# A change to a kernel

A Trainium2 kernel in Tile for eight cores. Each change is traced through the code before it is run; then its result is given, and at the end why.

## The inputs

From the reference program:

~~~python
D_MODEL = 2048
BATCH = 1
SEQ = 256
DEPTH = 1
GRID_W = 64
CTX_LEN = 256
EPS = 1e-6
N_MOD = 6
DN_HEADS = 8
DN_DK = 128
DN_DV = 128
DN_CONV = 5
DN_CHUNK = 64
MLA_HEADS = 8
MLA_Q_RANK = 512
MLA_KV_RANK = 256
MLA_NOPE = 128
MLA_ROPE = 64
MLA_V = 128
MLA_SCALE = (MLA_NOPE + MLA_ROPE) ** -0.5
Q_BLOCK = 128
ROPE_BASE = 10000.0
FN_GROUPS = 4
FN_GROUP_W = 256
N_BRANCH = 3
BRANCH_W = DN_HEADS * DN_DV
FF_HIDDEN = ((8 * D_MODEL + 3 * 256 - 1) // (3 * 256)) * 256
DN_QKV_W = DN_HEADS * (2 * DN_DK + DN_DV)
DN_Z_W = DN_HEADS * DN_DV
FN_W = FN_GROUPS * FN_GROUP_W
IN_SPLITS = (DN_QKV_W, DN_Z_W, 2 * DN_HEADS, 2 * DN_HEADS, MLA_Q_RANK, MLA_KV_RANK, MLA_ROPE, FN_W, N_BRANCH * D_MODEL)
N_IN = sum(IN_SPLITS)
kernel_name = "hybrid_dit_deltanet_fnet_mla"
_drawn_inputs = setup_float32
def setup_float32(seed: int = 0) -> dict:
    key = jax.random.key(0)
    ks = jax.random.split(key, 20)
    f32 = jnp.float32
    nrm = lambda k, shape, scale: jax.random.normal(k, shape, f32) * scale
    dt = jnp.exp(jax.random.uniform(ks[10], (DEPTH, 2, DN_HEADS), f32, minval=math.log(1e-3), maxval=math.log(1e-1)))
    return {
        "x": nrm(ks[0], (BATCH, SEQ, D_MODEL), 1.0),
        "c": nrm(ks[1], (BATCH, D_MODEL), 1.0),
        "ctx": nrm(ks[2], (BATCH, CTX_LEN, D_MODEL), 1.0),
        "c_ctx": nrm(ks[3], (D_MODEL,), 1.0),
        "w_ada": nrm(ks[4], (DEPTH, D_MODEL, N_MOD * D_MODEL), 0.5 * D_MODEL ** -0.5),
        "b_ada": nrm(ks[5], (DEPTH, N_MOD * D_MODEL), 0.02),
        "norm_g": 1.0 + nrm(ks[6], (DEPTH, 4, D_MODEL), 0.05),
        "w_in": nrm(ks[7], (DEPTH, D_MODEL, N_IN), D_MODEL ** -0.5),
        "dn_conv": nrm(ks[8], (DEPTH, DN_CONV, DN_QKV_W), DN_CONV ** -0.5),
        "dn_a_log": jnp.log(jax.random.uniform(ks[9], (DEPTH, 2, DN_HEADS), f32, minval=1.0, maxval=16.0)),
        "dn_dt_bias": dt + jnp.log(-jnp.expm1(-dt)),
        "dn_norm_g": 1.0 + nrm(ks[11], (DEPTH, DN_DV), 0.05),
        "mla_q_norm_g": 1.0 + nrm(ks[12], (DEPTH, MLA_Q_RANK), 0.05),
        "mla_kv_norm_g": 1.0 + nrm(ks[13], (DEPTH, MLA_KV_RANK), 0.05),
        "w_uq": nrm(ks[14], (DEPTH, MLA_Q_RANK, MLA_HEADS * (MLA_NOPE + MLA_ROPE)), MLA_Q_RANK ** -0.5),
        "w_ukv": nrm(ks[15], (DEPTH, MLA_KV_RANK, MLA_HEADS * (MLA_NOPE + MLA_V)), MLA_KV_RANK ** -0.5),
        "w_branch": nrm(ks[16], (DEPTH, N_BRANCH, BRANCH_W, D_MODEL), BRANCH_W ** -0.5),
        "w_out": nrm(ks[17], (DEPTH, D_MODEL, D_MODEL), D_MODEL ** -0.5),
        "w_ffn_in": nrm(ks[18], (DEPTH, D_MODEL, 2 * FF_HIDDEN), D_MODEL ** -0.5),
        "w_ffn_out": nrm(ks[19], (DEPTH, FF_HIDDEN, D_MODEL), FF_HIDDEN ** -0.5),
    }
def setup_float32(seed=0):
    import zlib
    import numpy as np
    out = dict(_drawn_inputs(seed))
    spreads = {}
    factors = {'dn_norm_g': 5.722, 'mla_q_norm_g': 8.0, 'mla_kv_norm_g': 8.0}
    for name, (base, spread) in spreads.items():
        noise = np.random.default_rng([zlib.crc32(name.encode()), seed]).standard_normal(out[name].shape)
        drawn = base * np.exp(spread * noise) if base else spread * noise
        out[name] = __import__('jax').numpy.asarray(drawn.astype(out[name].dtype))
    for name, factor in factors.items():
        out[name] = (out[name] * factor).astype(out[name].dtype)
    return out
def setup_inputs():
    return {k: jnp.asarray(v).astype(jnp.bfloat16) for k, v in setup_float32(0).items()}
~~~

## The kernel

This version passes the check below. Parts that the changes do not touch are left out, as marked.

~~~python
import math
import ml_dtypes
import numpy as np
import concourse.bass as bass
from concourse import mybir
BF = mybir.dt.bfloat16
F32 = mybir.dt.float32
AF = mybir.ActivationFunctionType
ALU = mybir.AluOpType
# ... lines 10 to 18 stand in the diff
    ident = np.eye(128)
    ones = np.ones((128, 128))
    tri = [(J <= I) * 1.0, (J >= I) * 1.0]
    mstrict = [np.where(J < I, 0.0, NEG), np.where(J > I, 0.0, NEG)]
# ... lines 23 to 59 left out
    mq = np.zeros((128, 8))
    mkv = np.zeros((128, 8))
    for r in range(8):
        for p in range(MS):
            j = MS * r + p
            if 32 <= j < 544:
                mq[p, r] = 1.0
            if 544 <= j < 800:
                mkv[p, r] = 1.0
    parts = [("ident", ident), ("ones", ones), ("tri", np.concatenate(tri, 1)), ("ms", np.concatenate(mstrict, 1)),
             ("mi", np.concatenate(mincl, 1)), ("krs", krs), ("dup", dup), ("mq", mq), ("mkv", mkv),
# ... lines 71 to 87 left out
def kernel(tc, ins, outs):
    nc = tc.nc
    allc, off, dw_np, sel_np = _consts()
    c_dram = nc.inline_tensor(allc, name="c_all")
    dw_dram = nc.inline_tensor(dw_np, name="c_dw")
# ... lines 93 to 100 stand in the diff
    with tc.sbuf_pool(name="wp", bufs=1) as wp, tc.sbuf_pool(name="sb", bufs=1) as sb, \
            tc.psum_pool(name="ps", bufs=3) as pp, \
            tc.manual_schedule(engines={ET.SP, ET.PE, ET.DVE, ET.Activation, ET.Pool}):
        def psD(shape, dt=F32, name="pd"):
            return pp.tile(shape, dt, name=name, tag="d", bufs=3)
        def psM(shape, dt=F32, name="pm"):
            return pp.tile(shape, dt, name=name, tag="m", bufs=2)
        def psF(shape, dt=F32, name="pf"):
            return pp.tile(shape, dt, name=name, tag="f", bufs=2)
        def st(shape, dt=BF, name="t", tag=None, bufs=1):
            return sb.tile(shape, dt, name=name, tag=tag or name, bufs=bufs)
        OVB, OVC, OVD, OVE = 53248, 69632, 94208, 110592
        def ov(shape, name, off, dt=BF):
            return wp.tile(shape, dt, name=name, offset=off)
# ... lines 115 to 120 left out
        misc = ov([MS, 8, 512], "misc", OVE)
        ccx = [tc.collective(replica_groups=GRP, shared_outs=[ssa[:], hTt[0][:], hTt[1][:], misc[:]], sems=4)]
        cch = [ccx[0].__enter__()]
        def bcast(i, dst, src):
            cc = cch[0]
            n = cc.remote_dma_broadcast_einops(dst, src, remote_sem=cc.sems[i], repeat="R p f -> S p R f")
            cc.wait_inc(cc.sems[i], n, acquire=[dst])
# ... lines 128 to 134 left out
        wuq = ov([MS, 6, 256], "wuq", 143360)
        wkv = st([MS, 3, 256], name="wkv")
        gqk = st([MS, 9], name="gqk")
        G.memset(wuq[:], 0.0)
        G.memset(wkv[:], 0.0)
        G.memset(gqk[:], 0.0)
        stage = st([128, 128], name="stage")
        V.memset(stage[:], 0.0)
        cstg = st([32, 128], name="cstg")
        const = st([128, NC], name="const")
        def cst(n, a=0, b=None):
            o, w = off[n]
# ... lines 147 to 156 stand in the diff
        for t in range(2):
            A.dma_start(out=stage[32 + 4 * t:36 + 4 * t, :], in_=ins["norm_g"][0][:, bass.ds(pida * 256 + t * 128, 128)])
        for j in range(3):
            A.dma_start(out=stage[108 + 5 * j:113 + 5 * j, :], in_=ins["dn_conv"][0][:, bass.ds(pida * 128 + j * 1024, 128)])
        A.dma_start(out=stage[123:124, :], in_=ins["dn_norm_g"][:, :])
        ada01 = [ov([128, 16, 256], f"ada{s}", OVB + 8192 * s) for s in range(2)]
        def ada_src(s, k0, k1):
            return ins["w_ada"][0][k0 * 128:k1 * 128, bass.ds(pid * 256 + s * 2048, 256)].rearrange("(k p) c -> p k c", p=128)
# ... lines 165 to 167 left out
        win = ins["w_in"][0]
        def gate(dst, src):
            G.tensor_copy(dst, src)
        def wload(name, c0, n, o, ksplit=1, after=None):
            w = ov([128, 16, n], name, o)
            if after is not None:
                gate(w[0:1, 0:1, 0:2], after)
            kk = 16 // ksplit
            for q in range(ksplit):
                nc.sync.dma_start(out=w[:, q * kk:(q + 1) * kk, :],
                                  in_=win[q * kk * 128:(q + 1) * kk * 128, bass.ds(c0, n)].rearrange("(k p) c -> p k c", p=128))
            return w
        w_misc = wload("w_misc", 4096 + pid * MS, MS, 0)
        w_k = wload("w_k", pid * 128 + 1024, 128, 7552)
        epst = st([128, 1], F32, name="epst")
        V.memset(epst[:], EPS)
        lsc = st([128, 1], F32, name="lsc")
        V.memset(lsc[:], math.log((128 + 64) ** -0.5))
        lqs = st([128, 1], F32, name="lqs")
        V.memset(lqs[:], math.log(128 ** -0.5))
        l2c = st([128, 1], F32, name="l2c")
        V.memset(l2c[:], math.log(2.0))
        zero = st([128, 1], F32, name="zero")
        V.memset(zero[:], 0.0)
        one = st([128, 1], F32, name="one")
# ... lines 193 to 195 left out
        ident, ones = cst("ident"), cst("ones")
        def rs_ln(tmp, in_, n):
            A.activation(tmp, in_, AF.Ln, bias=epst[0:tmp.shape[0], :], scale=1.0 / n)
        def rs_exp(out, tmp, bias=None, scale=-0.5):
            A.activation(out, tmp, AF.Exp, bias=zero[0:tmp.shape[0], :] if bias is None else bias[0:tmp.shape[0], :], scale=scale)
        def rsqrt(out, in_, n, tmp, bias=None):
            rs_ln(tmp, in_, n)
            rs_exp(out, tmp, bias)
        def sg1(out, in_):
            A.activation(out, in_, AF.Exp, scale=-1.0)
        def sg2(t):
            A.activation(t, t, AF.Ln, bias=one[0:t.shape[0], :])
        def sg3(out, t):
            A.activation(out, t, AF.Exp, scale=-1.0)
# ... lines 210 to 213 left out
        def warm(n):
            wt = pp.tile([128, 256], F32, name="wt", tag="o", bufs=1)
            for _ in range(n):
                T.matmul(wt[:], lhsT=ident, rhs=const[:, 0:256], start=True, stop=True)
        cnt = [0]
        def evac(out, in_):
            cnt[0] += 1
            if cnt[0] % 2:
                A.copy(out, in_)
            else:
                V.tensor_copy(out, in_)
        for i in range(4):
            junk = st([128, 256], name="junk", tag="junk", bufs=2)
            V.scalar_tensor_tensor(junk[:], in0=xc[:, i, :], scalar=1.0, in1=xc[:, i, :], op0=ALU.mult, op1=ALU.mult, accum_out=ss[:, i:i + 1])
        bcast(0, ssa[:], ss[:])
        xsl = {l: ov([128, 2, 4, 128], f"xsl{l}", 122880 + 2048 * (l - 1)) for l in (1, 2)}
        for l in (1, 2):
            G.memset(xsl[l][:], 0.0)
        cps = psM([128, 32], BF, name="cps")
        T.transpose(cps[:], cstg[:], ident[0:32, 0:32])
# ... lines 234 to 237 left out
        sst = st([128, 4], F32, name="sst")
        V.tensor_reduce(sst[:], ssa[:].rearrange("p r f -> p f r"), axis=mybir.AxisListType.X, op=ALU.add)
        r0 = st([128, 4], F32, name="r0")
        r0t = st([128, 4], F32, name="r0t")
        rsqrt(r0[:], sst[:], 2048, r0t[:])
        sc = st([128, 32], name="sc")
        V.tensor_tensor(sc[:], cv[:], sgc[:], op=ALU.mult)
        scv = sc[:].rearrange("p (a k) -> p k a", a=2)
        hsrc = ov([128, 2, 512], "hsrc", OVC + 20480)
        xsn = ov([128, 4, 256], "xsn", OVC + 22528)
# ... lines 248 to 257 stand in the diff
        T.transpose(vps[:], stage[:], ident)
        V.tensor_copy(vec[:], vps[:])
        mps = psM([128, 2, 2, 2], name="mps")
# ... lines 261 to 267 left out
        smod = st([128, 2, 2], F32, name="smod")
        amod = st([128, 2, 2], F32, name="amod")
        ex = lambda ap: ap.unsqueeze(2).to_broadcast([128, 2, 2])
        V.tensor_tensor(smod[:], mps[:, 0], ex(bv[:, 0]), op=ALU.add)
# ... lines 272 to 280 stand in the diff
        selba = st([32, 4], name="selba")
        nc.sync.dma_start(out=selba[:], in_=sel_dram[bass.ds(pid * 32, 32), :])
        alog = st([128, 2], name="alog")
        dtb = st([128, 2], name="dtb")
        nc.sync.dma_start(out=alog[:], in_=ins["dn_a_log"][0][:, bass.ds(pid, 1)].rearrange("d o -> (d o)").partition_broadcast(128))
        nc.sync.dma_start(out=dtb[:], in_=ins["dn_dt_bias"][0][:, bass.ds(pid, 1)].rearrange("d o -> (d o)").partition_broadcast(128))
        w_v = wload("w_v", pid * 128 + 2048, 128, 11648)
# ... lines 288 to 290 left out
        misc_s = st([MS, 512], name="misc_s")
        mp = psM([MS, 512], name="mp")
# ... lines 293 to 298 left out
        A.activation(accs[1][:], kp[:].rearrange("p (a t) -> p a t", a=2), AF.Copy, scale=vec[:, 115:116])
        A.copy(misc_s[:], mp[:])
        bcast(3, misc[:], misc_s[:])
        w_z = wload("w_z", pid * 128 + 3072, 128, 15744, after=misc_s[0:1, 0:2])
        gate(const[0:1, NE1:NE1 + 2], misc_s[0:1, 0:2])
        nc.sync.dma_start(out=const[:, NE1:], in_=c_dram[:, NE1:])
        uq = ins["w_uq"][0]
        ukv = ins["w_ukv"][0]
        uqc, ukc = bass.ds(pid * 192, 192), bass.ds(pid * 256, 256)
        gq, gkv = ins["mla_q_norm_g"][0], ins["mla_kv_norm_g"][0]
# ... lines 309 to 311 left out
        D(out=gqk[:, 1:5], in_=gq[76:508].rearrange("(r p) -> p r", p=MS))
# ... lines 313 to 317 left out
        D(out=wuq[:, 1:5, 0:192], in_=uq[76:508, uqc].rearrange("(r p) c -> p r c", p=MS))
# ... lines 319 to 322 left out
        w_u = wload("w_u", (pid // 2) * 256 + 4960, 256, 19840, ksplit=2)
        dwt = st([128, 2, 2, 128], name="dwt")
        D(out=dwt[:], in_=dw_dram[bass.ds((pid % 2) * 128, 128), :].rearrange("p (a b c) -> p a b c", a=2, b=2))
# ... lines 326 to 387 left out
        def totok(src, dst, ev):
            tp = psD([128, 4, 128], BF, name="tp2")
            for c in range(4):
                T.transpose(tp[:, c, :], src[:, c * 128:(c + 1) * 128], ident)
            ev(dst[:], tp[:])
        ktok = ov([128, 4, 128], "ktok", 118784)
        vtok = ov([128, 4, 128], "vtok", 119808)
        yfm = st([128, 2, 256], name="yfm")
# ... lines 396 to 398 left out
        def dma_wfi(half, *qs, after=None):
            c0, n = (0, 384) if half == 0 else (384, 320)
            for q in qs:
                t_ = wfi[half, q] = ov([128, 2, 2, n], f"wfi{half}{q}", 3072 * q if half == 0 else 24576 + 2560 * q)
                if after is not None:
                    gate(t_[0:1, 0, 0, 0:2], after)
                for gu in range(2):
                    D(out=t_[:, :, gu, :], in_=ins["w_ffn_in"][0][q * 256:(q + 1) * 256, bass.ds(pid * 704 + gu * 5632 + c0, n)].rearrange("(k p) c -> p k c", p=128))
# ... lines 407 to 409 left out
        def mms(ps, n, fn, cost=1.0):
            for i in range(n):
                l_, r_ = fn(i)
                T.matmul(ps, lhsT=l_, rhs=r_, start=i == 0, stop=i == n - 1)
                yield cost
        dq, qv = [], []
        def later(*fns):
            dq.extend(fns)
# ... lines 418 to 421 left out
        def gates(b, tt, split=None):
            gp = psF([128, 2, 128], name="gp")
            for ct in range(2):
                yield from mms(gp[:, ct, :], 16, lambda i: (w_g[b][:, KO[i], ct * 128:(ct + 1) * 128], hT(KO[i], 256 + tt * 128, 384 + tt * 128)), 0.5)
            gt_ = st([128, 2, 128], F32, name="gt", tag="gt", bufs=2)
            sg1(gt_[:], gp[:])
            later(lambda: sg2(gt_[:]), lambda: sg3(tg[:, b, :, TK(tt)], gt_[:]))
        fmv = st([128, 4, 2], F32, name="fmv")
# ... lines 430 to 436 stand in the diff
            Pb = ps([128, 2, 128], name="Pb")
            for ct in range(2):
                def op(r):
                    src = ydn_a[:, r, TK(tt)] if b == 0 else yfm_a[:, r, (b - 1) * 256 + tt * 128:(b - 1) * 256 + tt * 128 + 128]
                    return wb[b][:, r, ct * 128:(ct + 1) * 128], src
                yield from mms(Pb[:, ct, :], 8, op, 0.5)
            flush()
            mm_ = st([128, 2, 128], F32, name="mm", tag="kB", bufs=4)
# ... lines 445 to 447 left out
            elif b == 2:
                V.tensor_tensor(acc2[tt][:], acc2[tt][:], mm_[:], op=ALU.add)
            else:
                mo = st([128, 2, 128], name=f"mo{tt}")
# ... lines 452 to 458 stand in the diff
                G.tensor_scalar(wuq[:, r, 0:192], wuq[:, r, 0:192], gqk[:, r:r + 1], None, op0=ALU.mult)
            for r in range(3):
                G.tensor_scalar(wkv[:, r, :], wkv[:, r, :], gqk[:, 6 + r:7 + r], None, op0=ALU.mult)
            for blk in range(4):
                sblk, sgn = (blk + 1, -1.0) if blk in (0, 2) else (blk - 1, 1.0)
                G.tensor_scalar(wuq[:, :, 192 + blk * 16:208 + blk * 16], wuq[:, :, 128 + sblk * 16:144 + sblk * 16], sgn, None, op0=ALU.mult)
        state = {}
        sta = [st([128, 8, 3], F32, name=f"sta{t}") for t in range(2)]
        def enter_y():
            nonlocal yfm_a, ydn_a
            yfm_a = ov([128, 8, 512], "yfm_a", OVE)
# ... lines 470 to 476 stand in the diff
        def filler():
            krp = psM([128, 512], name="krp")
            T.matmul(krp[:], lhsT=cst("krs")[0:MS], rhs=misc[:, 7, :], start=True, stop=True)
            krm = st([128, 512], name="krm")
            V.tensor_tensor(krm[:], krp[:], cst("cs"), op=ALU.mult)
            yield 2
            zp = psM([128, 256], name="zp")
            yield from mms(zp[:], 16, lambda i: (w_z[:, KO[i], :], hT(KO[i], 256, 512)))
            zsg = st([128, 256], F32, name="zsg")
            sg1(zsg[:], zp[:])
            later(lambda: sg2(zsg[:]), lambda: sg3(zsg[:], zsg[:]),
# ... lines 488 to 504 stand in the diff
            U = st([128, 2, 256], name="U")
            def u_mm(t, ps):
                up = ps([128, 256], name="up")
                yield from mms(up[:], 16, lambda i: (hT(KO[i], 256 + t * 128, 384 + t * 128), w_u[:, KO[i], :]))
                evac(U[:, t, :], up[:])
            yield from u_mm(0, psM)
            krp2 = psM([128, 512], name="krp2")
            T.matmul(krp2[:], lhsT=cst("dup"), rhs=krm[:], start=True, stop=True)
            krr = st([128, 512], name="krr")
            A.copy(krr[:], krp2[:])
            yield 2
            yield from u_mm(1, psF)
            flush()
            yield from m2(0, psM([128, 2, 2], name="m2p"))
            ada_load(2)
            ada_load(3)
            later(lambda: V.tensor_tensor(fmv[:, 0, :], m2s[:, 0, :], gv[:, 1], op=ALU.mult),
                  lambda: V.tensor_copy(fmv[:, 1, :], m2s[:, 1, :]))
            qps = psM([128, 2, 256], name="qps")
            for m in range(2):
                yield from mms(qps[:, m, :], 6, lambda r: (wuq[:, r, m * 128:(m + 1) * 128], misc[:, r, 256:512]))
# ... lines 526 to 530 left out
            yield from mms(knp[:], 3, lambda r: (wkv[:, r, 0:128], misc[:, 5 + r, :]), 2)
            flush()
            kn = ov([128, 512], "kn", OVC + 23552)
            V.tensor_tensor(kn[:], knp[:], rk[:], op=ALU.mult)
            vps2 = psM([128, 4, 128], name="vps2")
            for t in range(4):
# ... lines 537 to 547 stand in the diff
                qs = TK(qt)
                sp = psM([128, 512], name="sp")
                T.matmul(sp[:], lhsT=qn[:, qs], rhs=kn[:], start=True, stop=False)
                yield 2
                T.matmul(sp[:], lhsT=qr[:, qs], rhs=krr[:], start=False, stop=True)
                yield 2
                nmx = st([128, 1], F32, name="nmx", tag="nmx", bufs=2)
                V.tensor_reduce(nmx[:], sp[:], axis=mybir.AxisListType.X, op=ALU.max, negate=True)
                pe_ = st([128, 512], name="pe_", tag="kB", bufs=4)
                sm = st([128, 1], F32, name="sm", tag="sm", bufs=2)
                ri = st([128, 1], F32, name="ri", tag="ri", bufs=2)
                pn[qt] = st([128, 512], name="pn", tag="kB", bufs=4)
                later(lambda: A.activation(pe_[:], sp[:], AF.Exp, bias=nmx[:], accum_out=sm[:]),
                      lambda: (V.reciprocal(ri[:], sm[:]), V.tensor_scalar(pn[qt][:], pe_[:], ri[:], None, op0=ALU.mult)))
            pts = {}
            def ptr(qt):
                ptp = psM([128, 4, 128], BF, name="ptp")
                for t in range(4):
                    T.transpose(ptp[:, t, :], pn[qt][:, t * 128:(t + 1) * 128], ident)
                    yield 0.5
                pts[qt] = st([128, 4, 128], name="pt", tag="pt", bufs=2)
                evac(pts[qt][:], ptp[:])
            def pv(qt):
                ap_ = psM([128, 128], name="ap_")
                yield from mms(ap_[:], 4, lambda t: (va[:, t, :], pts[qt][:, t, :]), 0.5)
                evac(yfm[:, 1, qt * 128:qt * 128 + 128], ap_[:])
            dl = cst("dl").rearrange("p (l f) -> p l f", l=2)
            V1 = ov([128, 2, 512], "V1", OVC + 16384)
            def fp_mm(w_):
                fp = psF([128, 512], name="fp")
                yield from mms(fp[:], 2, lambda t: (U[:, t, w_ * 128:(w_ + 1) * 128], dl[:, t, :]), 2)
                A.copy(V1[:, w_, :], fp[:])
            yield from soft(0)
            yield from fp_mm(0)
            yield from soft(1)
            yield from fp_mm(1)
            yield from row_mm(0)
            yield from ptr(0)
# ... lines 586 to 588 left out
            yield from ptr(1)
            yield from pv(0)
            fy = psM([128, 256], name="fy")
            yield from mms(fy[:], 4, lambda i: (dwt[:, i // 2, i % 2, :], V1[:, i // 2, (i % 2) * 256:(i % 2) * 256 + 256]))
            evac(yfm[:, 0, :], fy[:])
            yield from pv(1)
            enter_y()
            yield from g1
            yield from gates(2, 0)
            yield from gates(0, 0)
            yield from merge(1, 0, psM)
            yield from merge(2, 0, psM)
            state["m"] = 1
            yield 0
            yield from m2(2, psM([128, 2, 2], name="m2q"))
            V.scalar_tensor_tensor(fmv[:, 2, :], in0=m2s[:, 2, :], scalar=1.0, in1=gv[:, 2], op0=ALU.add, op1=ALU.mult)
            V.tensor_tensor(fmv[:, 3, :], m2s[:, 3, :], gv[:, 3], op=ALU.mult)
            row_dg(1)
            yield from gates(1, 1)
            yield from row_mm(1)
            state["g"] = 1
            yield 0
            yield from gates(2, 1)
            dma_wfi(1, 1, 2, 3, 4, after=stt[0][0:1, 0:2])
            yield from gates(0, 1)
            state["h"] = 1
            yield 0
# ... lines 616 to 641 stand in the diff
        fq = filler()
        def fill(n, side=2):
            if qv:
                qv.pop(0)()
# ... lines 646 to 655 left out
            tap(1, t)
        qps_[0] = psF([128, 256], name="qp")
        proj(qps_[0][:], w_q, KO, True, True, 256)
        qps_[2] = psF([128, 512], name="qp2")
# ... lines 660 to 667 stand in the diff
            T.matmul(rb[:], lhsT=ident, rhs=cst("ms", d * 128, d * 128 + 128).unsqueeze(1).to_broadcast([128, 4, 128]), start=True, stop=False)
            rbs.append(rb)
        ea = st([128, 2], F32, name="ea")
        A.activation(ea[:], alog[:], AF.Exp)
# ... lines 672 to 677 left out
        bps = psD([128, 4, 4], name="bps")
# ... lines 679 to 685 left out
        V.tensor_tensor(y8[:, :, 2:4], bps[:, :, 2:4], dtb[:].unsqueeze(1).to_broadcast([128, 4, 2]), op=ALU.add)
        V.scalar_tensor_tensor(ab[:], in0=y8[:], scalar=-1.0, in1=y8[:], op0=ALU.mult, op1=ALU.max)
        A.activation(ab[:], ab[:], AF.Exp, scale=-1.0)
        A.activation(ab[:], ab[:], AF.Ln, bias=one[:])
        spx[1] = psM([128, 512], name="sp_")
        T.matmul(spx[1][:], lhsT=ones, rhs=sq[:], start=True, stop=True)
# ... lines 692 to 694 left out
        rs_ln(nrms[1][:], spx[1][:], 1.0)
# ... lines 696 to 699 left out
        V.scalar_tensor_tensor(sp8[:], in0=y8[:], scalar=0.0, in1=ab[:], op0=ALU.max, op1=ALU.add)
        gbf = st([128, 4, 2], name="gbf")
        V.scalar_tensor_tensor(gbf[:], in0=sp8[:, :, 2:4], scalar=-1.0, in1=ea[:].unsqueeze(1).to_broadcast([128, 4, 2]), op0=ALU.mult, op1=ALU.mult)
# ... lines 703 to 708 left out
        TT = ov([128, 2, 4, 128], "TT", OVC + 12288)
# ... lines 710 to 748 left out
        for d in range(2):
            fill(4 if not d else 6)
            tp = psD([128, 4, 128], BF, name="tp3")
# ... lines 752 to 766 left out
        def xsl_get(l):
            if l not in xsl:
                xsl[l] = ov([128, 2, 4, 128], f"xsl{l}", 11648 + 2048 * ((l - 3) % 2))
                G.memset(xsl[l][:], 0.0)
# ... lines 771 to 776 left out
        def vtail():
            totok(act[2], vtok, A.copy)
            tokmul(Vb, vtok, beta)
        qv.extend([lambda: tap0(2, A), lambda: (tap(2, 1), sigA(0)), lambda: (tap(2, 3), sigB(0)), lambda: (tap(2, 0), sigC(0)),
# ... lines 781 to 783 left out
        def cols(ap, s, par):
            return ap.rearrange("p c (n two s) -> p (c n) two s", two=2, s=s)[:, :, par, :]
        def cols1(ap, s, par):
            return ap.rearrange("p (n two s) -> p n two s", two=2, s=s)[:, :, par, :]
        QKT = ov([128, 2, 2, 128], "QKT", 120832)
        qTe = ov([128, 2, 2, 128], "qTe", 121856)
        e2 = st([128, 2, 2, 128], name="e2", tag="kA", bufs=4)
        eg = st([128, 2, 2, 128], name="eg", tag="kA", bufs=4)
        for l in range(1, 7):
            s = 1 << l
            xs = xsl_get(l)
            for d in range(2):
                src, dst = d, 1 - d
                xp = psD([128, 4, 64], name="xp")
                for c in range(4):
                    T.matmul(xp[:, c, :], lhsT=AT[:, d, c, :], rhs=cols1(Tm[:, d, c, :], s, src), start=True, stop=True)
                V.tensor_tensor(xs[:, d].rearrange("p c (n two s) -> p c n two s", two=2, s=s)[:, :, :, src, :], xp[:].rearrange("p c (n s) -> p c n s", s=s),
                                lvm[:, l - 1, d, :].rearrange("p (n s) -> p n s", s=s).unsqueeze(1).to_broadcast([128, 4, 64 // s, s]), op=ALU.mult)
                fill(FL)
            for d in range(2):
                src, dst = d, 1 - d
                if l < 6:
                    tq = psD([128, 4, 64], name="tq")
                    if not d:
                        T.matmul(tq[:].rearrange("p c i -> p (c i)"), lhsT=ident, rhs=cols(Tm[:, d], s, src), start=True, stop=False)
                    for c in range(4):
                        T.matmul(tq[:, c, :], lhsT=TT[:, d, c, :], rhs=cols1(xs[:, d, c, :], s, src), start=d == 1, stop=d == 1 or c == 3)
                    o_, i_ = cols(Tm[:, d], s, src), tq[:].rearrange("p c (n s) -> p (c n) s", s=s)
                    if d:
                        V.tensor_tensor(o_, o_, i_, op=ALU.add)
# ... lines 814 to 823 stand in the diff
                    fill(2)
                for b in (1, 2, 0):
                    wb[b] = ov([128, 8, 256], f"wb{b}", 122880 + 4096 * b)
                    D(out=wb[b][:], in_=ins["w_branch"][0][b][:, bass.ds(pid * 256, 256)].rearrange("(k p) c -> p k c", p=128))
                qT = nrm[0]
                rb2 = psD([128, 2, 2, 128], name="rb2")
                for d in range(2):
                    tri = cst("tri", d * 128, d * 128 + 128)
                    for c in range(2):
                        gl = gbf[:, 2 + c, d:d + 1].to_broadcast([128, 128])
                        T.matmul(rb2[:, d, c, :], lhsT=gl, rhs=tri, start=True, stop=False)
                        T.matmul(rb2[:, d, c, :], lhsT=tri, rhs=gng[:, 2 + c, d:d + 1].to_broadcast([128, 128]), start=False, stop=False)
                        T.matmul(rb2[:, d, c, :], lhsT=ident, rhs=cst("mi", d * 128, d * 128 + 128), start=False, stop=True)
                qv.append(lambda rb2=rb2: A.activation(e2[:], rb2[:], AF.Exp))
            if l == 5:
                while qv:
                    fill(2)
                qg = psD([128, 2, 128], name="qg")
# ... lines 842 to 844 left out
                qv.append(lambda qg=qg: V.tensor_tensor(QKT[:], e2[:], qg[:].unsqueeze(1).to_broadcast([128, 2, 2, 128]), op=ALU.mult))
# ... lines 846 to 848 left out
        for d in range(2):
            wps = psD([128, 4, 128], name="wps")
            for c in range(4):
                T.matmul(wps[:, c, :], lhsT=Kb[:, c, d, :], rhs=TT[:, d, c, :], start=True, stop=True)
            if d:
                V.tensor_scalar(nwT[:, d], wps[:], -1.0, None, op0=ALU.mult)
            else:
                A.activation(nwT[:, d], wps[:], AF.Copy, scale=-1.0)
        fill(4)
        rbg = psD([128, 2, 2, 128], name="rbg")
        for d in range(2):
            for c in range(2):
                gl = gbf[:, 2 + c, d:d + 1].to_broadcast([128, 128])
# ... lines 862 to 868 stand in the diff
        T.matmul(opt[:].rearrange("p c t -> p (c t)"), lhsT=ident, rhs=zb[:], start=True, stop=False)
        S = [None, None]
        order = ((0, 1, 2, 3), (1, 0, 3, 2))
        nacc = [0, 0]
        for step in range(4):
            vns = []
            for d in range(2):
                c = order[d][step]
                vp = psD([128, 128], name="vp")
                T.matmul(vp[:], lhsT=TT[:, d, c, :], rhs=Vb[:, c, d, :], start=True, stop=step == 0)
                if step:
                    T.matmul(vp[:], lhsT=nwT[:, d, c, :], rhs=S[d][:], start=False, stop=True)
                vn = st([128, 128], name="vn", tag="vn", bufs=4)
                if d:
                    A.copy(vn[:], vp[:])
# ... lines 884 to 887 left out
            for d in range(2):
                c = order[d][step]
                vn = vns[d]
                if step < 3:
                    dp = psD([128, 128], name="dp")
                    T.matmul(dp[:], lhsT=Kd[:, c, d, :], rhs=vn[:], start=True, stop=True)
                    Sn = st([128, 128], name="S", tag="S", bufs=4)
                    if step == 0:
                        V.tensor_copy(Sn[:], dp[:])
                    else:
                        V.scalar_tensor_tensor(Sn[:], in0=S[d][:], scalar=egl[:, c, d:d + 1], in1=dp[:], op0=ALU.mult, op1=ALU.add)
# ... lines 899 to 907 left out
        A.activation(osq[:], opt[:], AF.Square)
        fill(4)
        op_ = psD([128, 256], name="op_")
        T.matmul(op_[:], lhsT=ones, rhs=osq[:].rearrange("p c t -> p (c t)"), start=True, stop=True)
        orr = ov([128, 256], "orr", OVC + 18432 + 1024, F32)
        rsqrt(orr[:], op_[:], 128, orr[:])
        rz = ov([128, 256], "rz", OVC + 18432 + 2048, F32)
        V.tensor_tensor(rz[:], orr[:], zs[:], op=ALU.mult)
        ydn = st([128, 256], name="ydn")
        for c in range(2):
# ... lines 918 to 924 stand in the diff
            h2a.append(ov([128, 8, 256], f"h2a{t}", OVC + 8192 + 4096 * t))
        cc_next([x[:] for x in m_a + sta + h2a], 6)
        wo = ov([128, 16, 256], "wo", 135168)
        gate(wo[0:1, 0, 0:2], ydn[0:1, 0:2])
        D(out=wo[:], in_=ins["w_out"][0][:, bass.ds(pid * 256, 256)].rearrange("(k p) c -> p k c", p=128))
        until("m")
        run = lambda g: [None for _ in g]
        run(merge(0, 0, psM))
        until("g")
        Y, yg, ya, h2sT, S1 = {}, {}, {}, [], {}
        def y_mm(tt):
            Y[tt] = psM([128, 256], name=f"Y{tt}")
            for ct in range(2):
                for r in range(8):
                    T.matmul(Y[tt][:], lhsT=m_a[tt][:, r, ct * 128:(ct + 1) * 128], rhs=wo[:, 2 * r + ct, :], start=ct + r == 0, stop=ct + r == 8)
        def s_local(tt):
            yg_ = st([128, 256], F32, name="yg", tag="kA", bufs=4)
# ... lines 942 to 972 stand in the diff
            yield
            tp = psF([128, 2, 128], BF, name="tph")
            for ct in range(2):
                T.transpose(tp[:, ct, :], h2[:, ct * 128:(ct + 1) * 128], ident)
# ... lines 977 to 983 stand in the diff
        s_ya(0)
        c0 = s_chain(0)
        next(c0)
# ... lines 987 to 991 left out
        def dma_wfo(q, after):
            gate(wfo[0:1, 2 * q, 0, 0:2], after)
            sl = ins["w_ffn_out"][0][q * 1408:(q + 1) * 1408, bass.ds(pid * 256, 256)].rearrange("(r x) c -> r x c", r=2)
# ... lines 995 to 998 left out
        dma_wfi(1, 5, 6, 7, after=h2a[0][0:1, 0, 0:2])
# ... lines 1000 to 1002 left out
        for q in range(8):
            G.tensor_copy(wmx[:, 2 * q:2 * q + 2, :].rearrange("p k (g c) -> p k g c", g=2), wfi[1, q][:, :, :, 256:320])
        hid = [ov([128, 6, 128], f"hid{tt}", 118784 + 1536 * tt) for tt in range(2)]
        for tt in range(2):
            V.memset(hid[tt][:, 5, :], 0.0)
        hid_a = {}
        def ff(tt, p, mid=None, end=None):
            fg = psD([128, 2, 2, 128], name="fg")
# ... lines 1011 to 1022 left out
            sg = st([128, 2, 128], F32, name="sg", tag="gt", bufs=2)
            su = st([128, 2, 128], F32, name="su", tag="su", bufs=1)
# ... lines 1025 to 1042 left out
        def mid():
# ... lines 1044 to 1046 left out
            for q in (2, 3):
                dma_wfo(q, stt[1][0:1, 0:2])
# ... lines 1049 to 1051 left out
        for tt in range(2):
# ... lines 1053 to 1064 left out
        for tt in range(2):
            Z = psM([128, 256], name=f"Z{tt}")
            for j in range(6):
                kq = 64 if j == 5 else 128
                for r in range(8):
                    T.matmul(Z[:], lhsT=hid_a[tt, j // 2][0:kq, r, (j % 2) * 128:(j % 2) * 128 + 128], rhs=wfo[0:kq, r, j, :], start=j + r == 0, stop=j == 5 and r == 7)
            s5 = st([128, 1], F32, name="s5", tag="s5", bufs=2)
            junk = st([128, 256], name="junk", tag="junk", bufs=2)
# ... lines 1073 to 1083 stand in the diff
            D(out=outs[0][0, tt * 128:tt * 128 + 128, :], in_=fin[tt][:].rearrange("p r c -> p (r c)"))
        cc_next(None, 0)
~~~

## The check

Each version is built for the chip and then run in the instruction-level simulator with its race detector on. The run must end, and the outputs must be finite and agree with the reference within bounds. A version can fail by a data race, a semaphore race, a deadlock, NaN or inf, wrong values, a read of memory that it has not written, or a refusal by the build. The simulator fills memory that was never written with NaN and refuses most reads of bytes that still belong to an earlier tile. Tile gives a tile its slot at its first write; tiles of one tag take their slots in the order in which the code first writes them, while other ready work may be reordered; a deadlock over slots is found when the kernel is built.

## Change 1, to the kernel above

~~~diff
--- before.py
+++ after.py
@@ -10,9 +10,11 @@
 GRP = [list(range(8))]
 EPS = 1e-6
 NEG = -30000.0
+RD = math.sqrt(2048.0)
 MS = 108
 def input_shard_spec():
-    return {}
+    cols = (None, None, ("core_a", "core_b", "hbm"))
+    return {"x": cols, "ctx": cols}
 def _consts():
     i = np.arange(128)
     J, I = i[:, None], i[None, :]
@@ -93,8 +95,6 @@
     sel_dram = nc.inline_tensor(sel_np, name="c_sel")
     NC = allc.shape[1]
     NE0, NE1 = 256, 768
-    pid = nc.sync.partition_id()
-    pida = nc.scalar.partition_id()
     V, A, T, G = nc.vector, nc.scalar, nc.tensor, nc.gpsimd
     ET = mybir.EngineType
     DVE = ET.DVE
@@ -147,10 +147,12 @@
             return const[:, o + a:o + (w if b is None else b)]
         xc = st([128, 4, 256], name="xc")
         for h, nm in ((0, "ctx"), (1, "x")):
-            nc.sync.dma_start(out=xc[:, 2 * h:2 * h + 2, :], in_=ins[nm][0][:, bass.ds(pid * 256, 256)].rearrange("(i p) c -> p i c", p=128))
+            nc.sync.dma_start(out=xc[:, 2 * h:2 * h + 2, :], in_=ins[nm][0].rearrange("(i p) c -> p i c", p=128))
+        pid = nc.sync.partition_id()
         A.dma_start(out=cstg[0:16, :], in_=ins["c"][0].rearrange("(k f) -> k f", f=128))
         A.dma_start(out=cstg[16:32, :], in_=ins["c_ctx"].rearrange("(k f) -> k f", f=128))
         A.dma_start(out=const[:, 0:NE0], in_=c_dram[:, 0:NE0])
+        pida = nc.scalar.partition_id()
         bview = ins["b_ada"][0].rearrange("(s x) -> s x", x=2048)
         for t in range(2):
             A.dma_start(out=stage[96 + 6 * t:102 + 6 * t, :], in_=bview[:, bass.ds(pida * 256 + t * 128, 128)])
@@ -248,10 +250,11 @@
         for i in range(4):
             V.tensor_scalar(xsn[:, i, :], xc[:, i, :], r0[:, i:i + 1], None, op0=ALU.mult)
         tps = []
-        for t in range(2):
-            tp = psD([128, 4, 128], BF, name="tp")
-            for i in range(4):
-                T.transpose(tp[:, i, :], xsn[:, i, t * 128:(t + 1) * 128], ident)
+        for h in range(2):
+            tp = psD([128, 2, 2, 128], BF, name="tp")
+            for t in range(2):
+                for i in range(2):
+                    T.transpose(tp[:, t, i, :], xsn[:, 2 * h + i, t * 128:(t + 1) * 128], ident)
             tps.append(tp)
         vec = st([128, 128], F32, name="vec")
         vps = psM([128, 128], BF, name="vps")
@@ -272,9 +275,8 @@
         V.tensor_tensor(amod[:], mps[:, 1], ex(bv[:, 1]), op=ALU.add)
         V.scalar_tensor_tensor(amod[:], in0=amod[:], scalar=1.0, in1=ex(gv[:, 0]), op0=ALU.add, op1=ALU.mult)
         for t in range(2):
-            tp = tps[t]
-            A.activation(hsrc[:, t, 0:256], tp[:, 0:2, :].rearrange("p i f -> p (i f)"), AF.Identity, bias=smod[:, t, 1:2], scale=amod[:, t, 1:2])
-            V.tensor_scalar(hsrc[:, t, 256:512], tp[:, 2:4, :].rearrange("p i f -> p (i f)"), amod[:, t, 0:1], smod[:, t, 0:1], op0=ALU.mult, op1=ALU.add)
+            A.activation(hsrc[:, t, 0:256], tps[0][:, t].rearrange("p i f -> p (i f)"), AF.Identity, bias=smod[:, t, 1:2], scale=amod[:, t, 1:2])
+            V.tensor_scalar(hsrc[:, t, 256:512], tps[1][:, t].rearrange("p i f -> p (i f)"), amod[:, t, 0:1], smod[:, t, 0:1], op0=ALU.mult, op1=ALU.add)
             bcast(1 + t, hTt[t][:], hsrc[:, t, :])
         w_q = wload("w_q", pid * 128, 128, 3456, after=hsrc[0:1, 1:2, 300:302])
         nc.sync.dma_start(out=const[:, NE0:NE1], in_=c_dram[:, NE0:NE1])
@@ -430,7 +432,6 @@
         rows = st([128, 4, 256], F32, name="rows")
         gm1r, s3r, a3r, gm5r = (rows[:, q, :] for q in range(4))
         xa = [st([128, 256], F32, name=f"xa{t}") for t in range(2)]
-        xg = [st([128, 256], F32, name=f"xg{t}") for t in range(2)]
         acc2 = {}
         TK = lambda tt: slice(tt * 128, tt * 128 + 128)
         def merge(b, tt, ps):
@@ -452,7 +453,7 @@
                 V.tensor_tensor(mo[:], acc2[tt][:], mm_[:], op=ALU.add)
                 bcast(tt, m_a[tt][:], mo[:].rearrange("p c t -> p (c t)"))
                 if not tt:
-                    dma_wfi(0, 7, after=mo[0:1, 0, 0:2])
+                    dma_wfi(0, 6, 7, after=mo[0:1, 0, 0:2])
                     dma_wfi(1, 0, after=mo[0:1, 0, 0:2])
         def scale_mla():
             for r in range(6):
@@ -470,7 +471,7 @@
             ydn_a = ov([128, 8, 256], "ydn_a", 143360)
             cc_next([yfm_a[:], ydn_a[:]], 2)
             bcast(0, yfm_a[:], yfm[:].rearrange("p b t -> p (b t)"))
-            dma_wfi(0, 4, 5, after=yfm[0:1, 0, 0:2])
+            dma_wfi(0, 2, 3, after=yfm[0:1, 0, 0:2])
             state["y"] = 1
         yfm_a = ydn_a = None
         m_a, h2a = [], []
@@ -488,17 +489,17 @@
                   lambda: V.tensor_tensor(zs[:], zp[:], zsg[:], op=ALU.mult))
             rqt = psF([128, 260], name="rqt")
             rqp, rtp = rqt[:, 0:256], rqt[:, 256:260]
-            yield from mms(rqp, 6, lambda r: (cst("mq", r, r + 1)[0:MS].to_broadcast([MS, 128]), sqq[:, r, :]))
+            yield from mms(rqp, 1, lambda r: (ones[0:MS], sqb[:, 0:256]))
             rq = ov([128, 256], "rq", OVC + 21504, F32)
             csr = ov([128, 256], "csr", OVC + 22528, F32)
             for t in range(4):
-                yield from mms(rtp[:, t:t + 1], 3, lambda r: (sqk[:, r, t * 128:(t + 1) * 128], cst("mkv", 5 + r, 6 + r)[0:MS]), 0.2)
+                yield from mms(rtp[:, t:t + 1], 1, lambda r: (sqb[:, 256 + t * 128:384 + t * 128], ones[0:MS, 0:1]), 0.2)
             rs_ln(rq[:], rqp, 512)
             rt = st([128, 4], F32, name="rt")
             rs_ln(rt[:], rtp, 256)
             later(lambda: rs_exp(rq[:], rq[:], lsc), lambda: rs_exp(rt[:], rt[:]), lambda: V.tensor_tensor(csr[:], rq[:], cst("cs", 256, 512), op=ALU.mult))
             rkp = psM([128, 512], name="rkp")
-            yield from mms(rkp[:], 3, lambda r: (cst("mkv", 5 + r, 6 + r)[0:MS].to_broadcast([MS, 128]), sqk[:, r, :]), 2)
+            yield from mms(rkp[:], 1, lambda r: (ones[0:MS], sqb[:, 256:768]), 2)
             rk = ov([128, 512], "rk", 141312, F32)
             rs_ln(rk[:], rkp[:], 256)
             later(lambda: rs_exp(rk[:], rk[:]))
@@ -537,11 +538,6 @@
                 yield from mms(vps2[:, t, :], 3, lambda r: (misc[:, 5 + r, t * 128:(t + 1) * 128], wkv[:, r, 128:256]), 0.5)
             va = st([128, 4, 128], name="va")
             V.tensor_tensor(va[:], vps2[:], rt[:].unsqueeze(2).to_broadcast([128, 4, 128]), op=ALU.mult)
-            idf = st([128, 128], F32, name="idf", tag="krm")
-            onf = st([128, 128], F32, name="onf", tag="misc_s")
-            idonf.extend((idf, onf))
-            V.tensor_copy(idf[:], ident)
-            V.tensor_copy(onf[:], ones)
             row_dg(0)
             pn = {}
             def soft(qt):
@@ -616,26 +612,31 @@
             flush()
             yield from merge(1, 1, psM)
             yield from merge(2, 1, psM)
-        idonf = []
         stt = [st([128, 3], F32, name=f"stt{tt}") for tt in range(2)]
         dgs = {}
+        fsp = [st([128, 2, 2], F32, name=f"fsp{i}") for i in range(2)]
+        fhb = st([128, 2, 2], name="fhb")
         def row_dg(q2):
-            idf, onf = idonf
+            def split():
+                V.tensor_copy(fhb[:], fmv[:, 2 * q2:2 * q2 + 2, :])
+                V.tensor_copy(fsp[0][:], fhb[:])
+                V.tensor_tensor(fsp[1][:], fmv[:, 2 * q2:2 * q2 + 2, :], fsp[0][:], op=ALU.subtract)
+            later(split)
             for q in range(2):
                 for t in range(2):
-                    dgs[q, t] = st([128, 128], F32, name="dg", tag="dg", bufs=4)
-                    later(lambda dg=dgs[q, t], i=2 * q2 + q, t=t: V.tensor_scalar(dg[:], idf[:], fmv[:, i, t:t + 1], None, op0=ALU.mult))
+                    dgs[q, t] = st([128, 2, 128], name="dg", tag="dg", bufs=4)
+                    later(lambda dg=dgs[q, t], q=q, t=t: [V.tensor_scalar(dg[:, i, :], ident, fsp[i][:, q, t:t + 1], None, op0=ALU.mult) for i in range(2)])
         def row_mm(q2):
             flush()
             rwp = psM([128, 2, 256], name="rwp")
             for q in range(2):
                 for t in range(2):
-                    T.matmul(rwp[:, q, t * 128:(t + 1) * 128], lhsT=idonf[1][:], rhs=dgs[q, t][:], start=True, stop=True)
-                    yield 2
+                    for i in range(2):
+                        T.matmul(rwp[:, q, t * 128:(t + 1) * 128], lhsT=ones, rhs=dgs[q, t][:, i, :], start=i == 0, stop=i == 1)
+                    yield 1
             A.copy(rows[:, 2 * q2:2 * q2 + 2, :], rwp[:])
-            for tt in range(2):
-                x_, g_ = ((xg, gm1r), (xa, a3r))[q2]
-                later(lambda tt=tt: V.tensor_tensor(x_[tt][:], xc[:, 2 + tt, :], g_, op=ALU.mult))
+            for tt in range(2) if q2 else ():
+                later(lambda tt=tt: V.tensor_tensor(xa[tt][:], xc[:, 2 + tt, :], a3r, op=ALU.mult))
         def until(key):
             while key not in state:
                 fill(2)
@@ -660,8 +661,22 @@
         proj(qps_[2][:], w_v, KO[:8], True, False)
         sqq = ov([MS, 6, 256], "sqq", 135168)
         sqk = ov([MS, 3, 512], "sqk", 138240)
+        sqb = st([MS, 768], name="sqb")
+        mqf = st([128, 16], F32, name="mqf")
+        G.tensor_copy(mqf[:], cst("mq", 0, 16))
+        sqf = ov([MS, 2, 256], "sqf", 131072, F32)
+        skf = ov([MS, 512], "skf", 133120, F32)
         G.tensor_tensor(sqq[:], misc[:, 0:6, 256:512], misc[:, 0:6, 256:512], op=ALU.mult)
         G.tensor_tensor(sqk[:], misc[:, 5:8, :], misc[:, 5:8, :], op=ALU.mult)
+        G.tensor_tensor(sqf[:], sqq[:, 1:3, :], sqq[:, 3:5, :], op=ALU.add)
+        G.tensor_tensor(sqf[:, 0, :], sqf[:, 0, :], sqf[:, 1, :], op=ALU.add)
+        for q in (0, 5):
+            G.tensor_scalar(sqf[:, 1, :], sqq[:, q, :], mqf[0:MS, q:q + 1], None, op0=ALU.mult)
+            G.tensor_tensor(sqb[:, 0:256] if q else sqf[:, 0, :], sqf[:, 0, :], sqf[:, 1, :], op=ALU.add)
+        G.tensor_scalar(skf[:], sqk[:, 0, :], mqf[0:MS, 13:14], None, op0=ALU.mult)
+        G.tensor_tensor(skf[:], skf[:], sqk[:, 1, :], op=ALU.add)
+        G.tensor_scalar(sqk[:, 2, :], sqk[:, 2, :], mqf[0:MS, 15:16], None, op0=ALU.mult)
+        G.tensor_tensor(sqb[:, 256:768], skf[:], sqk[:, 2, :], op=ALU.add)
         rbs = []
         for d in range(2):
             rb = psD([128, 4, 128], name="rb")
@@ -814,10 +829,16 @@
                     else:
                         A.copy(o_, i_)
                 np_ = psD([128, 4, 64], name="np_")
-                T.matmul(np_[:].rearrange("p c i -> p (c i)"), lhsT=ident, rhs=cols(TT[:, d], s, dst), start=True, stop=False)
+                va_ = d == 1 and l > 2
+                if not va_:
+                    T.matmul(np_[:].rearrange("p c i -> p (c i)"), lhsT=ident, rhs=cols(TT[:, d], s, dst), start=True, stop=False)
                 for c in range(4):
-                    T.matmul(np_[:, c, :], lhsT=xs[:, d, c, :], rhs=cols1(TT[:, d, c, :], s, dst), start=False, stop=c == 3)
-                A.copy(cols(TT[:, d], s, dst), np_[:].rearrange("p c (n s) -> p (c n) s", s=s))
+                    T.matmul(np_[:, c, :], lhsT=xs[:, d, c, :], rhs=cols1(TT[:, d, c, :], s, dst), start=va_, stop=va_ or c == 3)
+                o_, i_ = cols(TT[:, d], s, dst), np_[:].rearrange("p c (n s) -> p (c n) s", s=s)
+                if va_:
+                    V.tensor_tensor(o_, o_, i_, op=ALU.add)
+                else:
+                    A.copy(o_, i_)
                 fill(FL)
             if l == 4:
                 while qv:
@@ -862,7 +883,7 @@
                 T.matmul(rbg[:, d, c, :], lhsT=gl, rhs=cst("tri", d * 128, d * 128 + 128), start=True, stop=True)
         A.activation(eg[:], rbg[:], AF.Exp)
         G.tensor_tensor(qTe[:], eg[:], qT[:].rearrange("p (c t) -> p c t", c=2).unsqueeze(1).to_broadcast([128, 2, 2, 128]), op=ALU.mult)
-        dma_wfi(0, 0, 1, 2, 3)
+        dma_wfi(0, 0, 1)
         FS = 6
         opt = pp.tile([128, 2, 128], F32, name="opt", tag="o", bufs=1)
         ops = [opt[:, c, :] for c in range(2)]
@@ -918,7 +939,7 @@
             V.scalar_tensor_tensor(ydn[:, c * 128:(c + 1) * 128], in0=ops[c], scalar=vec[:, 123:124], in1=rz[:, c * 128:(c + 1) * 128], op0=ALU.mult, op1=ALU.mult)
         until("y")
         bcast(1, ydn_a[:], ydn[:])
-        dma_wfi(0, 6, after=ydn[0:1, 0:2])
+        dma_wfi(0, 4, 5, after=ydn[0:1, 0:2])
         for t in range(2):
             m_a.append(ov([128, 8, 256], f"m_a{t}", OVC + 4096 * t))
         for t in range(2):
@@ -942,31 +963,28 @@
             V.tensor_tensor(yg_[:], Y[tt][:], gm1r, op=ALU.mult)
             junk = st([128, 256], name="junk", tag="junk", bufs=2)
             A.activation(junk[:], Y[tt][:], AF.Square, accum_out=stt[tt][:, 0:1])
-            junk3 = st([128, 256], name="junk", tag="junk", bufs=2)
-            A.activation(junk3[:], yg_[:], AF.Square, accum_out=stt[tt][:, 2:3])
-            junk2 = st([128, 256], name="junkv", tag="junk", bufs=2)
-            V.scalar_tensor_tensor(junk2[:], in0=Y[tt][:], scalar=1.0, in1=xg[tt][:], op0=ALU.mult, op1=ALU.mult, accum_out=stt[tt][:, 1:2])
+            for i, k_, o_ in ((1, 2.0 / RD, xc[:, 2 + tt, :]), (2, 1.0, yg_[:])):
+                junk2 = st([128, 256], name="junkv", tag="junk", bufs=2)
+                V.scalar_tensor_tensor(junk2[:], in0=yg_[:], scalar=k_, in1=o_, op0=ALU.mult, op1=ALU.mult, accum_out=stt[tt][:, i:i + 1])
             yg[tt] = yg_
             bcast(2 + tt, sta[tt][:], stt[tt][:])
         def s_ya(tt):
             ya_ = st([128, 256], F32, name="ya", tag="kA", bufs=4)
-            V.tensor_tensor(ya_[:], yg[tt][:], a3r, op=ALU.mult)
+            V.scalar_tensor_tensor(ya_[:], in0=yg[tt][:], scalar=RD, in1=a3r, op0=ALU.mult, op1=ALU.mult)
             ya[tt] = ya_
+        sst48 = st([128, 2], F32, name="sst48")
+        G.tensor_scalar(sst48[:], sst[:, 2:4], 1.0 / 2048, EPS, op0=ALU.mult, op1=ALU.add)
+        def prs(out, in_):
+            G.tensor_scalar(out, in_, 2048 * EPS, -0.5, op0=ALU.add, op1=ALU.pow)
         def s_chain(tt):
             SS = st([128, 3], F32, name=f"SS{tt}")
             V.tensor_reduce(SS[:], sta[tt][:].rearrange("p r f -> p f r"), axis=mybir.AxisListType.X, op=ALU.add)
-            sm_ = st([128, 5], F32, name=f"sm{tt}")
-            r1, r1d, r1s, u, r2 = (sm_[:, i:i + 1] for i in range(5))
-            rl = st([128, 1], F32, name=f"rl{tt}")
-            rs_ln(rl[:], SS[:, 0:1], 2048)
-            rs_exp(r1d, rl[:], l2c)
-            rs_exp(r1s, rl[:], None, -1.0)
-            rs_exp(r1, rl[:])
-            V.scalar_tensor_tensor(u, in0=SS[:, 1:2], scalar=r1d, in1=sst[:, 2 + tt:3 + tt], op0=ALU.mult, op1=ALU.add)
-            V.scalar_tensor_tensor(u, in0=SS[:, 2:3], scalar=r1s, in1=u, op0=ALU.mult, op1=ALU.add)
-            V.tensor_scalar(u, u, 0.0, None, op0=ALU.max)
-            rs_ln(rl[:], u, 2048)
-            rs_exp(r2, rl[:])
+            sm_ = st([128, 4], F32, name=f"sm{tt}")
+            r1, u, r2, r1f = (sm_[:, i:i + 1] for i in range(4))
+            prs(r1, SS[:, 0:1])
+            G.scalar_tensor_tensor(u, in0=SS[:, 2:3], scalar=r1, in1=SS[:, 1:2], op0=ALU.mult, op1=ALU.add)
+            G.scalar_tensor_tensor(u, in0=u, scalar=r1, in1=sst48[:, tt:tt + 1], op0=ALU.mult, op1=ALU.add)
+            G.tensor_scalar(r2, u, EPS, -0.5, op0=ALU.max, op1=ALU.pow)
             V.scalar_tensor_tensor(ya[tt][:], in0=ya[tt][:], scalar=r1, in1=xa[tt][:], op0=ALU.mult, op1=ALU.add)
             h2 = st([128, 256], name=f"h2_{tt}")
             V.scalar_tensor_tensor(h2[:], in0=ya[tt][:], scalar=r2, in1=s3r, op0=ALU.mult, op1=ALU.add)
@@ -977,7 +995,8 @@
             h2s = st([128, 256], name=f"h2s{tt}")
             (V.tensor_copy if tt else A.copy)(h2s[:], tp[:].rearrange("p a b -> p (a b)"))
             bcast(4 + tt, h2a[tt][:], h2s[:])
-            V.scalar_tensor_tensor(yg[tt][:], in0=yg[tt][:], scalar=r1, in1=xc[:, 2 + tt, :], op0=ALU.mult, op1=ALU.add)
+            V.tensor_scalar(r1f, r1, RD, None, op0=ALU.mult)
+            V.scalar_tensor_tensor(yg[tt][:], in0=yg[tt][:], scalar=r1f, in1=xc[:, 2 + tt, :], op0=ALU.mult, op1=ALU.add)
         y_mm(0)
         s_local(0)
         flush()
@@ -1073,11 +1092,11 @@
             A.activation(junk[:], Z[:], AF.Square, accum_out=s5[:])
             bcast(6 + 2 * tt, s5a[tt][:], s5[:])
             yg_ = st([128, 256], F32, name="yh", tag="kB", bufs=4)
-            V.tensor_tensor(yg_[:], Z[:], gm5r, op=ALU.mult)
+            V.scalar_tensor_tensor(yg_[:], in0=Z[:], scalar=RD, in1=gm5r, op0=ALU.mult, op1=ALU.mult)
             s6 = st([128, 1], F32, name="s6", tag="s6", bufs=2)
             V.tensor_reduce(s6[:], s5a[tt][:].rearrange("p r f -> p f r"), axis=mybir.AxisListType.X, op=ALU.add)
             r3 = st([128, 1], F32, name="r3", tag="r3", bufs=2)
-            rsqrt(r3[:], s6[:], 2048, s6[:])
+            prs(r3[:], s6[:])
             of = st([128, 256], name="of", tag="of", bufs=2)
             V.scalar_tensor_tensor(of[:], in0=yg_[:], scalar=r3[:], in1=yg[tt][:], op0=ALU.mult, op1=ALU.add)
             bcast(7 + 2 * tt, fin[tt][:], of[:])
~~~

### Trace

1. The diff in order.
 - Constant `RD`; `input_shard_spec` shards the columns of x and ctx; `pid` and `pida` are taken later.
 - xc loads a whole local shard.
 - `tps` is regrouped by h (PSUM tag "d").
 - `xg` is removed.
 - The `dma_wfi(0, …)` calls are redistributed.
 - The rank-norm matmuls read a new `sqb`.
 - `idf`/`onf` go, and row_dg/row_mm use bf16 pairs (`fsp`, `fhb`, `dg`).
 - New Pool sums `sqf`, `skf`, `sqb`, `mqf`, the first two at offsets 131072 and 133120.
 - TT update: a Vector add for d=1, l>2.
 - s_local, s_chain and the final norm use pow on Pool with RD folded in.

2. Shard. With eight cores on 2048 columns a shard is [256, 256], and `rearrange("(i p) c -> p i c", p=128)` gives [128, 2, 256], equal to `xc[:, 2*h:2*h+2, :]`. The printed uses of `pid` (`ada_src`, `w_misc`) come after its new line, and those of `pida` (the stage loads) after its own. Whether the three axis names number the shards as `partition_id` does is not printed.

3. tps. Old `tp` t held i=0..3. Now `tps[h][:, t, i]` holds the transpose of `xsn[:, 2*h+i, t*128:…]`. For t=1, hsrc columns 0:256 read `tps[0][:, 1]`, that is i=0,1, ctx, as before; 256:512 read `tps[1][:, 1]`, x. Each tile is 1 KiB, two of three slots. ScalarE and VectorE now read different banks.

4. wfi order. Half 0 of q covers 3072q to 3072q+3072. Each of 0..7 is loaded once: 0,1 after rbg; 2,3 in enter_y; 4,5 after ydn; 6,7 after mo. Could 2,3 (6144..12288) hit something live in enter_y? Among the tiles in the region are w_q (3456..7552), w_k (7552..11648), and the starts of w_v and of xsl3/xsl5 (11648..13696). The old call put q=4,5 (12288..18432) there, across all of xsl4/xsl6's 13696..15744, so enter_y falls after the last `xsl_get` in the passing version, and change 1 leaves the `fill` calls in place. row_mm's yields go from four of 2 to four of 1, so the filler may advance slightly further per fill. Does that pull enter_y before l=6? Two row_mm calls, only row_mm(0) ahead of enter_y, save 4 units, while the norm matmuls also shrink: 6 to 1, 3 to 1 at cost 2, and 12 to 4 at 0.2, about 5+4+1.6. Total about 15 units less ahead of enter_y.

5. Correction to step 4: the filler's position does shift earlier, by about 15 cost units. The fill routine and FL are left out, so the distance from enter_y to the last xsl cannot be formed. The removed work is a small part of the roughly hundred-odd units that the filler has ahead of `enter_y` (z 16, u 32, q 12, k 6, soft 8 among them), and the lines after the loop still hold `fill(4)` and the FS fills. If enter_y did come before xsl 5 or 6, the old q=4 choice would collide too; q=3 ends at 12288 and touches only xsl3/xsl5, so the new choice is the less exposed one.

6. Masks. MS=108. mq: r=0 partial (j≥32); r=1..4 cover j=108..539, all ones; r=5 covers 540..543. `sqf` = (1+3, 2+4), then summed to rows 1..4. The loop adds q=0 into `sqf[:, 0]`, then q=5 (truthy) into `sqb[:, 0:256]`. mkv: r=5 is column 8+5=13, r=6 is full, r=7 is column 15. `cst("mq", 0, 16)` spans mq and mkv, which are adjacent in `parts`. They lie past ident, ones, tri, ms (768 columns = NE1), whose DMA was issued long before; Tile orders the Pool copy on it. Every partition of sqb 0..107 and all 768 columns are written before the matmuls.

7. Overlay. sqf is 2·256·4 = 2048 bytes, 131072..133120; skf runs 133120..135168; sqq starts at 135168. The next printed owner is wb[2] (131072..135168), whose DMA is traced at l=4, after the Pool sums; its wait on their release has no cycle. The earlier owner, if any, is not printed. sb growth: sqb 1536 + mqf 64 + four small tiles, against 2048 for xg freed; no net growth.

8. Norm matmuls. `ones[0:MS]` as lhsT [108,128] with `sqb[:, 0:256]` gives [128,256] column sums; rtp's lhsT [108,128] and rhs [108,1] gives [128,1]. In rqt's bank the later start clears bits but not rqp's data: the Trainium skill's PSUM page says `first_mm` clears bits, not data, over the bank, and rqp is complete by then.

9. row_dg. `split` is queued ahead of the four dg lambdas. fhb = bf16(fmv), fsp[0] its fp32 copy, fsp[1] the remainder. dg's two planes go through ones with start at i=0, stop at i=1; each of the four column groups closes before the next opens. For row_dg(0) fmv 0,1 were queued before a flush; for row_dg(1) they are written directly just above. Tag "dg" has 4 slots; row_mm(0) consumes them before the second set. Loop variables are bound by default arguments. fsp, fhb and dgs are defined before `fq = filler()`.

10. TT add. For d=1, l=3..6, each c matmul has start and stop True on its own 64 columns, so np_ holds only the product; the Vector adds it to o_ with a single PSUM input. For l=1,2 or d=0, va_ is False and the identity path is unchanged. The Vector write follows the matmuls that read the same TT columns, a WAR Tile tracks. Values agree up to the same bf16 rounding.

11. s_chain algebra. r1' = (SS0+2048·EPS)^-0.5 = r1/RD. ya = yg·RD·a3, times r1' gives yg·a3·r1. u = (S2·r1' + S1)·r1' + sst/2048 + EPS with S1 = (2/RD)·Σyg·x: 2·r1/2048 = 2·r1'/RD, and r1²/2048 = r1'². The floor at EPS keeps pow finite. The residual uses r1f = r1'·RD. The final norm has Z·RD·gm5 with the same prs. `sst[:, 2:4]` are the x rows, written early.

12. Pool operands: all of SS, sm_, sst48, s6 lie in SBUF, fp32, same partitions, so the PSUM ban is not met and no core reads another core's partitions. Whether Pool takes `scalar_tensor_tensor` and pow, the Trainium skill does not say. Pool's FIFO has gates ahead: the h2a[0] gate needs c0's broadcast and the last uses of the tiles that held its destination's bytes, all of which precede it, so no circular wait. s_local's junk passes three tiles through two slots, with Vector's third waiting for whichever slot comes free first, that of ScalarE's Square or that of Vector's own first.

13. Weighing: numbers agree throughout and each new read has a writer. The riskiest accesses are sqf/skf at 131072, closed on the later side by wb[2] being traced after them, and the Pool pow forms, legal as to memory. The forecast is a pass, with a build refusal or an unseen tenant of that overlay as the residual.

Verdict before the run: it passes the check (chance of passing: 75 in 100).

### Result

The version was refused by the build.

~~~text
AssertionError: tensor_scalar on nc.gpsimd: op0=add and op1=pow must each be one of bypass, add, subtract, mult, max, min, is_equal, is_gt, is_ge, is_le, is_lt, the Pool engine's TENSOR_SCALAR op set (neuron-cc: NCC_IXCG966 "Instruction engine check failed (Pool)"; a bit-vector op pair is a Vector-engine-only form there, NCC_IBIR766). not_equal and the bit-vector ops run on nc.vector.tensor_scalar; divide, pow, mod and abs_max on neither engine's tensor_scalar
~~~

## Trying a fix

The message refuses a Pool `tensor_scalar` with `op0=add` and `op1=pow`; this pair stands in `prs`, first reached by `prs(r1, SS[:, 0:1])` in `s_chain`. Step 12 left pow on Pool open. The second pow form is `r2`, with max and pow, and the final norm calls `prs` too. The message bars pow from Vector's `tensor_scalar` as well, so a change of engine does not cure it. The repair must supply (SS + 2048·EPS)^-0.5, which is exp(-0.5·ln(SS/2048 + EPS) - ln RD): ScalarE's `rsqrt` with a bias tile. For `r2`, u already holds EPS, so Ln takes a zero bias. The two Pool `scalar_tensor_tensor` steps combine only [128,1] operands, so `tensor_scalar` with mult and add, both in the printed list, computes them and keeps them on Pool.

~~~diff
--- before.py
+++ after.py
@@ -190,4 +190,6 @@
         l2c = st([128, 1], F32, name="l2c")
         V.memset(l2c[:], math.log(2.0))
+        lrd = st([128, 1], F32, name="lrd")
+        V.memset(lrd[:], -math.log(RD))
         zero = st([128, 1], F32, name="zero")
         V.memset(zero[:], 0.0)
@@ -976,5 +978,5 @@
         G.tensor_scalar(sst48[:], sst[:, 2:4], 1.0 / 2048, EPS, op0=ALU.mult, op1=ALU.add)
         def prs(out, in_):
-            G.tensor_scalar(out, in_, 2048 * EPS, -0.5, op0=ALU.add, op1=ALU.pow)
+            rsqrt(out, in_, 2048, out, lrd)
         def s_chain(tt):
             SS = st([128, 3], F32, name=f"SS{tt}")
@@ -983,7 +985,9 @@
             r1, u, r2, r1f = (sm_[:, i:i + 1] for i in range(4))
             prs(r1, SS[:, 0:1])
-            G.scalar_tensor_tensor(u, in0=SS[:, 2:3], scalar=r1, in1=SS[:, 1:2], op0=ALU.mult, op1=ALU.add)
-            G.scalar_tensor_tensor(u, in0=u, scalar=r1, in1=sst48[:, tt:tt + 1], op0=ALU.mult, op1=ALU.add)
-            G.tensor_scalar(r2, u, EPS, -0.5, op0=ALU.max, op1=ALU.pow)
+            G.tensor_scalar(u, SS[:, 2:3], r1, SS[:, 1:2], op0=ALU.mult, op1=ALU.add)
+            G.tensor_scalar(u, u, r1, sst48[:, tt:tt + 1], op0=ALU.mult, op1=ALU.add)
+            G.tensor_scalar(u, u, EPS, None, op0=ALU.max)
+            A.activation(r2, u, AF.Ln, bias=zero[:])
+            rs_exp(r2, r2)
             V.scalar_tensor_tensor(ya[tt][:], in0=ya[tt][:], scalar=r1, in1=xa[tt][:], op0=ALU.mult, op1=ALU.add)
             h2 = st([128, 256], name=f"h2_{tt}")
~~~

No pow is left in the printed lines, and Pool's remaining ops are mult, add and max. Ln and Exp already served these norms, in place too for `orr`. `lrd` adds one small tile, less than the removed `xg` leaves free. The two pointer scalars of each Pool step are both fp32, and one instruction requires that the two share a dtype. The residual risk is a fault that the refusal hid: the shard order, an unseen tenant under `sqf`, or a Pool rule on two pointer scalars. Chance of passing: 79 in 100.

The patched version passed the check.

The run confirms that the build accepts the patched lines and that the check passes; the patched version was not run on a chip. It cures the fault for the check: no pow remains in the printed lines. It gives up forming the inverse roots on Pool, so each takes an Ln and an Exp on ScalarE. The `u` steps could also stand on the Vector engine. No run tested the two `scalar_tensor_tensor` replacements alone, so they are not proven needed.

## Why change 1 failed

The deciding rule comes from the build's message: both ops of a Pool `tensor_scalar` must be in its printed set. Before the change these lines were safe because `rs_ln` and `rs_exp` formed the roots by activations on ScalarE, and the sums in `u` ran on the Vector engine. Whether Pool's `scalar_tensor_tensor` would have been refused was not run.

On a chip. The build refuses this version, so no program exists and nothing reaches a chip.

The trace in hindsight. Step 12 left open whether Pool takes these instruction forms, and step 13 then called the pow forms "legal as to memory" and kept a build refusal as a mere residual. Operand placement says nothing about the ALU ops that an engine accepts. Step 1 also counts `s_local` among the users of pow on Pool; its printed lines hold no pow, and they compute on ScalarE and the Vector engine.

The printed code gave a warning. The version before the change formed every printed inverse root through `rs_ln` and `rs_exp` on ScalarE, and the Pool `tensor_scalar` calls in its printed lines use only mult. Pow first appears in `prs` and in the `r2` line. The Trainium skill's page "Trainium Architecture — The Big Picture" gives transcendentals to ScalarE and counts sqrt among those that VectorE is not for, which makes a fractional power on Pool worth suspecting.

The recounted numbers hold: `sqf` and `skf` take 2048 bytes each and end at 135168; the filler saving before `enter_y` is 5 + 1.6 + 4 + 4 = 14.6; the `RD` algebra of step 11 agrees. The patched version keeps that algebra and passed, so the check found no fault in the lines that the patch left alone.

To carry over. When a change moves arithmetic onto Pool's `tensor_scalar`, check both op0 and op1 against the set that the builder accepts there, as well as where the operands lie; pow is outside that set, and outside the Vector engine's `tensor_scalar` too.
